# A change to a kernel

A Trainium2 kernel in raw Bass. Each change is traced through the code before it is run; then its result is given, and at the end why.

## The inputs

From the reference program:

~~~python
D_MODEL = 1024
BATCH = 1
SEQ = 512
DEPTH = 1
CHUNK = 64
CONV_CH = D_MODEL
CONV_WIDTH = 31
SG_WIDTH = D_MODEL
SG_HEADS = 8
SG_HEAD_DIM = SG_WIDTH // SG_HEADS
SG_BLOCK = 128
N_GROUPS = 4
EXPERTS_PER_GROUP = 8
N_EXPERTS = N_GROUPS * EXPERTS_PER_GROUP
TOP_K = 2
D_EXPERT = D_MODEL // 2
EXPERT_BLOCK = 256
IN_COLS = 2 * CONV_CH + 2 * SG_WIDTH + 2 * D_MODEL
EPS = 1e-6
N_HEADS_A = 8
HEAD_DIM_A = 64
N_IDX_HEADS = 16
IDX_DIM = 64
TOPK_MAX = 256
N_HEADS_B = 8
QK_NOPE_DIM = 64
QK_ROPE_DIM = 32
V_DIM_B = 64
Q_LORA = 384
KV_LORA = 256
D_MIX = N_HEADS_A * HEAD_DIM_A + N_HEADS_B * V_DIM_B
D_FF = 2816
ROPE_THETA = 10000.0
Q_BLOCK = 128
PROJ_SIZES = (
    N_HEADS_A * HEAD_DIM_A,
    HEAD_DIM_A,
    HEAD_DIM_A,
    N_IDX_HEADS * IDX_DIM,
    IDX_DIM,
    N_IDX_HEADS,
    Q_LORA,
    KV_LORA,
    QK_ROPE_DIM,
)
D_PROJ = sum(PROJ_SIZES)
_drawn_inputs = setup_inputs
def setup_inputs(seed=0):
    out = dict(first_inputs(seed))
    for name, value in second_inputs(seed + 1).items():
        if name != "x":
            out[name + "_2"] = value
    return out
def setup_inputs(seed=0):
    import zlib
    import numpy as np
    out = dict(_drawn_inputs(seed))
    spreads = {}
    factors = {'conv_ln_g': 2.897,
     'sg_ln_g': 3.708,
     'sg_ln_b': 3.307,
     'b_sg': 4.55,
     'b_router_group': 3.818,
     'b_router_expert': 4.312,
     'g_q_lat_2': 5.801,
     'g_kv_lat_2': 3.269,
     'g_ffn2_2': 3.158}
    for name, (base, spread) in spreads.items():
        noise = np.random.default_rng([zlib.crc32(name.encode()), seed]).standard_normal(out[name].shape)
        drawn = base * np.exp(spread * noise) if base else spread * noise
        out[name] = __import__('jax').numpy.asarray(drawn.astype(out[name].dtype))
    for name, factor in factors.items():
        out[name] = (out[name] * factor).astype(out[name].dtype)
    return out
~~~

## The kernel

This version passes the check below. Parts that the changes do not touch are left out, as marked.

~~~python
from contextlib import ExitStack
import numpy as np
import concourse.bass as bass
from concourse import mybir
P = 128
T = 512
TT = T // P
D = 1024
KT = D // P
EPS = 1e-6
CONV_W = 31
PAD = CONV_W - 1
# ... lines 13 to 21 left out
PASSES = (TOP * T) // CAP + EXPERTS
FF = 2816
FT = FF // P
HALF = D // 2
BIG = 1.0e5
NEG = -1.0e30
FAR = -3.0e38
MARK = -3.3e38
AWAY = 99.0
HA, HDA, HI, HB = 8, 64, 16, 8
NOPE, ROPE, VB = 64, 32, 64
# ... lines 33 to 38 stand in the diff
CK, CN = 2, 512
# ... lines 40 to 48 left out
C_WO, G_WO = 64, 16
C_UP = [72, 166]
G_UP = [18, 38]
N_UP = 11
C_DN = [116, 210]
G_DN = [29, 49]
C_MIX, G_MIX, N_MIX = 138, 31, 5
C_MO, G_MO = 158, 36
ROWS_G = (G_WO, G_DN[0], G_MO, G_DN[1])
TURNED = (19, 32, 39)
K_ID, K_ONE, K_UP, K_RA, K_RB = 0, 128, 256, 384, 512
K_CB = 640
K_IOTA = 1152
K_TOK = 1216
K_HALF = 1220
# ... lines 64 to 71 stand in the diff
    c[:, K_UP:K_UP + P] = p[:, None] < p[None, :]
    def rotation(starts, half):
        m = np.zeros((P, P), np.float32)
        for s in starts:
            for j in range(half):
                m[s + half + j, s + j] = -1
                m[s + j, s + half + j] = 1
        return m
# ... lines 80 to 87 left out
        return np.arange(T, dtype=np.float32)[None, :] * inv.astype(np.float32)[:, None]
    a = angles(HDA)[p % (HDA // 2)]
    c[:, K_CA:K_CA + T], c[:, K_SA:K_SA + T] = np.cos(a), np.sin(a)
    b = angles(ROPE)[p % (ROPE // 2)]
# ... lines 92 to 97 stand in the diff
        def sb(name, n, dt=F32):
            return ctx.enter_context(nc.sbuf_tensor(name, [P, n], dt))
        def sem(name):
            return ctx.enter_context(nc.semaphore(name))
        NR = GROUPS + EXPERTS
        const = sb("const", K_N)
# ... lines 104 to 120 left out
        whi_ = sb("w_hi", SPLIT * CK * CN, F32R)
        wlo_ = sb("w_lo", SPLIT * CK * CN, F32R)
        stat_mean = sb("stat_mean", T)
        stat_std = sb("stat_std", T)
        eps_col = eps_t[:, 0:1]
        sq_ = sb("sq", 2 * T)
        junk = sb("unused_squares", T)
        def tiles(t, n=T):
            return t[:, :].rearrange("p (k n) -> p k n", n=n)
        xT, sq = tiles(xT_), tiles(sq_)
        raw = raw_[:, :].rearrange("p (s k n) -> p s k n", s=RAW, k=CK)
        whi = whi_[:, :].rearrange("p (s k n) -> p s k n", s=SPLIT, k=CK)
        wlo = wlo_[:, :].rearrange("p (s k n) -> p s k n", s=SPLIT, k=CK)
# ... lines 134 to 157 left out
        with ExitStack() as c1:
            hhi_ = c1.enter_context(nc.sbuf_tensor("h_hi", [P, KT * T], F32R))
            hlo_ = c1.enter_context(nc.sbuf_tensor("h_lo", [P, KT * T], F32R))
            with nc.sbuf_tensor("arena1", [P, AR + 112], F32) as ar1:
                pass
            row_weight, small = ar1[:, AR:AR + PASSES + 4], ar1[:, AR + PASSES + 4:AR + 112]
            with ExitStack() as c2:
                ahi_ = c2.enter_context(nc.sbuf_tensor("act_hi", [P, FT * T], F32R))
                alo_ = c2.enter_context(nc.sbuf_tensor("act_lo", [P, FT * T], F32R))
                gated_ = c2.enter_context(nc.sbuf_tensor("gated", [P, 4 * T], F32))
            with ExitStack() as c3:
                c3.enter_context(nc.sbuf_tensor("branch_lead", [P, 8448], F32))
                shi_ = c3.enter_context(nc.sbuf_tensor("branch_hi", [P, KT * T], F32R))
                slo_ = c3.enter_context(nc.sbuf_tensor("branch_lo", [P, KT * T], F32R))
            with ExitStack() as c4:
# ... lines 173 to 179 stand in the diff
            pass
        hhi, hlo = tiles(hhi_), tiles(hlo_)
        ahi, alo = tiles(ahi_), tiles(alo_)
        shi, slo = tiles(shi_), tiles(slo_)
        ohi, olo = tiles(ohi_), tiles(olo_)
# ... lines 185 to 187 left out
        APW = PAD + T
# ... lines 189 to 217 left out
        psum = ctx.enter_context(nc.psum_tensor("psum", [P, 8, T], F32))
# ... lines 219 to 227 left out
        w_hi = sem("w_hi_ready")
        w_lo = sem("w_lo_ready")
        w_used = sem("w_used")
# ... lines 231 to 272 left out
        def group_read(eng, g):
            if g >= 0:
                eng.wait_ge(evac[g % 2], seen(g))
        chain = {"d": 0}
        def dlink(eng, ins):
            chain["d"] += 1
            ins.then_inc(dchain, 1)
            eng.wait_ge(dchain, chain["d"])
        cnt = dict.fromkeys(("sq_act", "sq_pe", "inverse"), 0)
        cnt["rsq"], cnt["rroot"], cnt["mean"] = 5 * TT, TT + 3, 3
        def square(eng, src, gain=1.0):
# ... lines 284 to 287 left out
        def squares(eng, src, tile_wait, n=KT, gain=None):
# ... lines 289 to 291 left out
        def sum_squares(eng, b, n=KT):
# ... lines 293 to 297 left out
        def root(eng, b, width=D):
# ... lines 299 to 309 left out
        def turn_half(eng, bt, half, ready=None):
# ... lines 311 to 353 left out
        def spread_read(eng, n, bt):
# ... lines 355 to 366 stand in the diff
                if k == spread_at:
                    spread(eng, n - 3, bt)
        def load_chunk(eng, c, slot, src, second=None, n2=0):
            if not isinstance(c, int) or c >= RAW:
                eng.wait_ge(w_lo, c - RAW + 1)
            if second is None:
                eng.dma_start(raw[:, slot, :, :], src).then_inc(w_raw[slot], 16)
# ... lines 374 to 401 stand in the diff
            mm.then_inc(w_used, 1)
        def mul_group(eng, c0, g, xh, xl, i=0, step=0):
# ... lines 404 to 487 left out
        def pool_block1(pool):
# ... lines 489 to 491 left out
            pool.wait_ge(sg_in, 48)
# ... lines 493 to 498 stand in the diff
            tiles_ = [(a, t) for t in range(TT) for a in range(CK)] if last else [(a, t) for a in range(CK) for t in range(TT)]
# ... lines 500 to 508 stand in the diff
        def pe_block1(pe):
# ... lines 510 to 627 left out
            for g in (G_WO, G_WO + 1):
                group_read(pe, g - 2)
# ... lines 630 to 636 stand in the diff
                        for q in range(4):
# ... lines 638 to 922 left out
        def residual_rows(dve, stage, half, used, scale=None, ts=range(TT)):
# ... lines 924 to 980 left out
        late = raw_[:, 2560:2560 + PASSES * EXPERTS].rearrange("p (n e) -> p n e", e=EXPERTS)
# ... lines 982 to 1375 left out
            pool.sem_inc(moe["done"], 1)
# ... lines 1377 to 1414 left out
        def pe_ffn(pe, j):
# ... lines 1416 to 1421 left out
            for half in range(2):
                g = G_DN[j] + half
# ... lines 1424 to 1430 stand in the diff
        def act_ffn(act, j):
# ... lines 1432 to 1482 left out
        def dve_ffn(dve, j):
# ... lines 1484 to 1557 left out
            for n in range(SPLIT, 2 * N_UP):
# ... lines 1559 to 1561 left out
                if n == N_UP + 3:
                    mean_of_first(dve, 8 * TT if j == 0 else 12 * TT)
# ... lines 1564 to 1580 stand in the diff
        w_uv = ar3[:, 11520:12544].rearrange("p (k n) -> p k n", k=2)
        kB = tiles(ar3[:, 12544:16640])
        vB = tiles(ar3[:, 16640:18688])
        qi = tiles(ar3[:, 18688:22784])
        qB = qi
# ... lines 1586 to 1626 stand in the diff
                slot = (C_MIX + k) % RAW
                sp.dma_start(raw[:, slot, :, dst:dst + n], wv[:, 2 * (k % 4):2 * (k % 4) + 2, src:src + n]).then_inc(s, 16)
            with nc.allow_non_contiguous_dma(reason="narrow columns"):
# ... lines 1630 to 1637 stand in the diff
                    load_chunk(sp, C_MIX + 4 * g + k, (C_MIX + k) % RAW, wv[:, 2 * k:2 * k + 2, c:c + CN])
            for k in range(12, 16):
                sp.wait_ge(w_lo, C_MIX + k - RAW + 1)
# ... lines 1641 to 1647 stand in the diff
                    sp.dma_start(part[:, k, :].rearrange("p (h f) -> p h f", f=NOPE),
                                 wkv[k][:, :, o:o + NOPE]).then_inc(mx["w_ukv_in"], 16)
            for k in range(4):
                load_chunk(sp, C_MIX + 16 + k, (C_MIX + k) % RAW, wv[:, 2 * k:2 * k + 2, C_QA:C_QA + CN])
# ... lines 1652 to 1668 stand in the diff
                lhs, rhs = qB[0:HQ, h, b * P:b * P + P], kB[0:HQ, h, 0:S]
# ... lines 1670 to 1677 left out
        def turn_p(pe, u):
# ... lines 1679 to 1683 left out
            for t in range(b + 1):
                mm = pe.transpose(psum[:, 2 + u % 2, t * P:t * P + P], p_buf[u % NP][:, t * P:t * P + P], ident)
# ... lines 1686 to 1693 stand in the diff
                    o = j * 64
                    lhs = vB[:, t, (h + j) * VB:(h + j + 1) * VB] if kind == "B" else kv_tok[:, t, 0:HDA]
                    mm = pe.matmul(psum[o:o + 64, 4 + h // 2, b * P:b * P + P], lhs, pT_buf[(u + j) % NT][:, t * P:t * P + P],
# ... lines 1697 to 1707 stand in the diff
                for t in range(TT):
                    mm = pe.transpose(psum[:, 7, t * P:t * P + P], mixb[:, KV, t * P:t * P + P], ident)
                mm.then_inc(mx["kv_t"], 1)
            def index_pair(p):
                q, b = idx_pairs[p]
# ... lines 1713 to 1721 stand in the diff
                    rows = slice(64 * j, 64 * j + 64)
# ... lines 1723 to 1729 stand in the diff
                    if k in (2, 4):
                        mm.then_inc(sq_u, 1)
            for c in range(4, 4 * N_MIX):
# ... lines 1733 to 1735 left out
                if c == 8:
# ... lines 1737 to 1754 stand in the diff
                if c == 17:
                    sum_latents()
            pe.wait_ge(mx["w_ukv_in"], 64)
            pe.wait_ge(mx["lat"], 5)
            for q in range(HB // 2):
# ... lines 1760 to 1791 stand in the diff
                elif u < len(units) and u % 2 == 0:
                    scores(pe, u)
                    scores(pe, u + 1)
                if 5 <= u < len(units) + 5:
# ... lines 1796 to 1814 stand in the diff
            square_half(act, 1, 1, (TT - 1,))
# ... lines 1816 to 1818 left out
            for k in range(3, 6):
# ... lines 1820 to 1826 stand in the diff
                    mx["kv_tok"], 1)
# ... lines 1828 to 1859 left out
            for h in range(HB):
                act.wait_ge(mx["k_nope"], h // 2 + 1)
                half = slice(h % 2 * NOPE, h % 2 * NOPE + NOPE)
                act.activation(kB[0:NOPE, h, :], psum[half, h // 2, :], ACT.Copy).then_inc(mx["k_nope_in"], 1)
# ... lines 1864 to 1872 stand in the diff
                act.activation(p_buf[u % NP][:, 0:P * (b + 1)], p_buf[u % NP][:, 0:P * (b + 1)], ACT.Exp,
# ... lines 1874 to 1879 left out
            def p_t(u):
                b = units[u][2]
                act.wait_ge(at_["p_t"], u + 1)
                if u >= NT:
# ... lines 1884 to 1893 stand in the diff
                if 1 <= u < len(units) + 1:
# ... lines 1895 to 1903 stand in the diff
                    square_half(act, 2, 0, range(TT))
# ... lines 1905 to 1922 stand in the diff
            def sine(r):
                kind = ropes[r][1]
                dve.wait_ge(mx["rot"], r + 1)
                if r >= 3:
                    dve.wait_ge(mx["rope"], r - 2)
# ... lines 1928 to 1942 stand in the diff
                        sine(r)
                    if r > rs[0]:
                        rotated(r - 1)
            def accumulate(q):
                if q == 0:
                    dve.wait_ge(mx["kv_tok"], 2)
                for j in range(2):
                    for i, b in enumerate((3, 2, 1)):
                        dve.wait_ge(mx["relu"], 3 * q + i + 1)
                        part, w = relu_of(q, b)[:, j, :], wi_tok[:, b, 2 * q + j:2 * q + j + 1]
                        if q == 0 and j == 0:
                            dve.tensor_scalar(sc[b], part, w, None, ALU.mult).then_inc(mx["acc"], 1)
                        else:
# ... lines 1956 to 1961 stand in the diff
# ... lines 1962 to 1966 left out
            for c in range(3, 20):
# ... lines 1968 to 1972 left out
# ... lines 1973 to 2023 stand in the diff
# ... lines 2024 to 2028 left out
                if u >= NP:
                    dve.wait_ge(at_["p_t"], u - NP + 1)
# ... lines 2031 to 2040 stand in the diff
                dve.reciprocal(p_inv[:, u % NP:u % NP + 1], p_sum[:, u % NP:u % NP + 1]).then_inc(at_["inverse"], 1)
            def divide(u):
# ... lines 2043 to 2049 stand in the diff
                if 2 <= u < len(units) + 2:
# ... lines 2051 to 2060 stand in the diff
                    residual_rows(dve, 2, 0, C_MO + 4)
# ... lines 2062 to 2066 left out
        def pool_mix(pool):
            pool.wait_ge(tables_in, 48)
            pool.wait_ge(w_used, C_MIX)
            for r in range(R_QA):
                group_read(pool, G_MIX + rot_group[r])
                if r >= 3:
                    pool.wait_ge(mx["rope"], r - 2)
                pool.tensor_tensor(cos_at(r), ropes[r][0], cos_of[ropes[r][1]], ALU.mult).then_inc(mx["cos"], 1)
# ... lines 2075 to 2088 stand in the diff
                p_u = p_buf[u % NP][:, 0:P * (b + 1)]
                pool.tensor_scalar(p_u, p_u, p_inv[:, u % NP:u % NP + 1], None, ALU.mult).then_inc(at_["p_pool"], 1)
# ... lines 2091 to 2179 left out
~~~

## The check

Each version is built for the chip and then run in the instruction-level simulator with its race detector on. The run must end, and the outputs must be finite and agree with the reference within bounds. A version can fail by a data race, a semaphore race, a deadlock, NaN or inf, wrong values, a read of memory that it has not written, or a refusal by the build. The simulator fills memory that was never written with NaN and refuses most reads of bytes that still belong to an earlier tile. The race detector takes semaphore waits and drains, with what follows from them, as order. Queue order serves between TensorE's matmuls and transposes, except in the row-tile case below; on another engine it does not order a compute instruction's write after an earlier compute instruction's read, whatever the distance. It also counts as data races, when nothing orders them, two engines on one PSUM bank and 32-partition quadrant, reads included; two matmuls from different row tiles of one tiling mode into one bank and quadrant; and two Pool instructions in which different Q7 cores both read or both write the same 16 partitions, the cores being counted from each operand's start partition. A wait on an engine's compute instruction covers its earlier compute instructions. Most reads of SBUF or PSUM bytes last written under another tensor's name are refused, padding included.

## Change 1, to the kernel above

~~~diff
--- before.py
+++ after.py
@@ -33,6 +33,7 @@
 QL, KVL = 384, 256
 C_QA, C_KA, C_VA, C_QI = 0, 512, 576, 640
 C_KI, C_WI, C_CQ, C_CKV, C_KR = 1664, 1728, 1744, 2128, 2384
+NARROW = 384
 TOPK = 128
 RAW, SPLIT = 4, 2
 WSLOTS = 3
@@ -64,8 +65,10 @@
 K_CA = 1224
 K_SA, K_CBT, K_SB = K_CA + T, K_CA + 2 * T, K_CA + 3 * T
 K_N = K_CA + 4 * T
+K_Q = K_N
+K_ALL = K_Q + P + 2 * T
 def constants():
-    c = np.zeros((P, K_N), np.float32)
+    c = np.zeros((P, K_ALL), np.float32)
     p = np.arange(P)
     c[:, K_ID:K_ID + P] = np.eye(P)
     c[:, K_ONE:K_ONE + P] = 1
@@ -92,6 +95,8 @@
     rope = ((p >= NOPE) & (p < NOPE + ROPE))[:, None]
     c[:, K_CBT:K_CBT + T] = np.where(rope, np.cos(b), 1)
     c[:, K_SB:K_SB + T] = np.where(rope, np.sin(b), 0)
+    c[:, K_Q:K_Q + P] = rotation(range(0, P, ROPE), ROPE // 2)
+    c[:, K_Q + P:K_Q + P + T], c[:, K_Q + P + T:K_ALL] = np.cos(b), np.sin(b)
     return c
 def program(nc, A, out):
     with ExitStack() as ctx:
@@ -173,7 +178,7 @@
                 c4.enter_context(nc.sbuf_tensor("attention_lead", [P, 8192], F32))
                 ohi_ = c4.enter_context(nc.sbuf_tensor("attention_hi", [P, KT * T], F32R))
                 c4.enter_context(nc.sbuf_tensor("attention_gap", [P, 256], F32))
-                olo_ = c4.enter_context(nc.sbuf_tensor("attention_lo", [P, KT * T], F32R))
+                olo_ = c4.enter_context(nc.sbuf_tensor("attention_lo", [P, KT * T // 2], F32R))
             with nc.sbuf_tensor("arena3", [P, AR], F32) as ar3:
                 pass
         with nc.sbuf_tensor("expert_input", [P, 2 * KT * T], F32) as hx_:
@@ -355,12 +360,12 @@
             eng.wait_ge(bc_r, n)
             eng.tensor_copy(stat_std[:, :], psum[:, bt, :]).then_inc(evac[(bt // 4) % 2], 1)
             eng.wait_ge(evac[(bt // 4) % 2], seen(TURNED[n - 1]) - 1)
-        def first_group(eng, c0, g, n, ready, spread_at):
+        def first_group(eng, c0, g, n, ready, spread_at, ms=range(4)):
             bt = 4 * ((g + 1) % 2)
             group_read(eng, g - 2)
             for k in range(4):
                 eng.wait_ge(lo_r, n * KT + max(2 if n == 4 else 4, 2 * k + 2))
-                mul_chunk(eng, c0, k, g, (2 * k, 2 * k + 1), hhi, hlo, k == 0, k == 3)
+                mul_chunk(eng, c0, k, g, (2 * k, 2 * k + 1), hhi, hlo, k == 0, k == 3, ms=ms)
                 if k == 0:
                     ready()
                     turn_half(eng, bt, 1)
@@ -374,28 +379,28 @@
             else:
                 eng.dma_start(raw[:, slot, :, 0:CN // 2], src).then_inc(w_raw[slot], 16)
                 eng.dma_start(raw[:, slot, :, CN // 2:CN], second).then_inc(w_raw2[slot], 16)
-        def split_hi(eng, c0, k, i=0, step=0, up=None):
+        def split_hi(eng, c0, k, i=0, step=0, up=None, n=CN):
             slot = (c0 + k) % RAW
             eng.wait_ge(w_raw[slot], 16 * ((c0 + k) // RAW + 1) + i * (16 * step // RAW))
             if up is not None:
                 eng.wait_ge(w_raw2[slot], 16 * (up // RAW + 1) + i * (16 * step // RAW))
             if step or c0 + k >= SPLIT:
                 eng.wait_ge(w_used, c0 + k - SPLIT + 1 + i * step)
-            eng.activation(whi[:, (c0 + k) % SPLIT, :, :], raw[:, slot, :, :], ACT.Copy).then_inc(w_hi, 1)
-        def split_lo(eng, c0, k, i=0, step=0):
+            eng.activation(whi[:, (c0 + k) % SPLIT, :, 0:n], raw[:, slot, :, 0:n], ACT.Copy).then_inc(w_hi, 1)
+        def split_lo(eng, c0, k, i=0, step=0, n=CN):
             slot, s = (c0 + k) % RAW, (c0 + k) % SPLIT
             eng.wait_ge(w_hi, c0 + k + 1 + i * step)
-            eng.tensor_tensor(wlo[:, s, :, :], raw[:, slot, :, :], whi[:, s, :, :].bitcast(F32),
+            eng.tensor_tensor(wlo[:, s, :, 0:n], raw[:, slot, :, 0:n], whi[:, s, :, 0:n].bitcast(F32),
                               ALU.subtract).then_inc(w_lo, 1)
         def mm3(eng, o, w_h, w_l, x_h, x_l, first, last):
             eng.matmul(o, w_h, x_h, start=first, stop=False)
             eng.matmul(o, w_h, x_l, start=False, stop=False)
             return eng.matmul(o, w_l, x_h, start=False, stop=last)
-        def mul_chunk(eng, c0, k, g, kts, xh, xl, first, last, i=0, step=0):
+        def mul_chunk(eng, c0, k, g, kts, xh, xl, first, last, i=0, step=0, ms=range(4)):
             s = (c0 + k) % SPLIT
             eng.wait_ge(w_lo, c0 + k + 1 + i * step)
             for a in range(CK):
-                for m in range(4):
+                for m in ms:
                     f = slice(m * P, m * P + P)
                     mm = mm3(eng, bank(g, m), whi[:, s, a, f], wlo[:, s, a, f], xh[:, kts[a], :], xl[:, kts[a], :],
                              first and a == 0, last and a == CK - 1)
@@ -493,6 +498,8 @@
             for t in range(TT):
                 pool.wait_ge(rn_r, t + 1)
                 pool.tensor_tensor(x_tok[:, t, :], x_tok[:, t, :], b_rows, ALU.add).then_inc(xb_r, 1)
+        def each(t, n=KT):
+            return [t[:, k, :] for k in range(n)]
         def mul_rows(eng, c, g, kts, xh, xl, first, last):
             s = c % SPLIT
             eng.wait_ge(w_lo, c + 1)
@@ -500,9 +507,9 @@
             for a, t in tiles_:
                 f = slice(t * P, t * P + P)
                 o, kt, end = bank(g, t), kts[a], last and a == CK - 1
-                eng.matmul(o, xh[:, kt, f], whi[:, s, a, :], start=(first and a == 0), stop=False)
-                eng.matmul(o, xl[:, kt, f], whi[:, s, a, :], start=False, stop=False)
-                mm = eng.matmul(o, xh[:, kt, f], wlo[:, s, a, :], start=False, stop=end)
+                eng.matmul(o, xh[kt][:, f], whi[:, s, a, :], start=(first and a == 0), stop=False)
+                eng.matmul(o, xl[kt][:, f], whi[:, s, a, :], start=False, stop=False)
+                mm = eng.matmul(o, xh[kt][:, f], wlo[:, s, a, :], start=False, stop=end)
                 if end and t < TT - 1:
                     mm.then_inc(row_done, 1)
             mm.then_inc(w_used, 1)
@@ -630,7 +637,7 @@
                 for k in range(4):
                     if g == G_WO:
                         pe.wait_ge(lo_r, 3 * KT + 2 * k + 2)
-                    mul_rows(pe, C_WO + 4 * (g - G_WO) + k, g, (2 * k, 2 * k + 1), hhi, hlo, k == 0, k == 3)
+                    mul_rows(pe, C_WO + 4 * (g - G_WO) + k, g, (2 * k, 2 * k + 1), each(hhi), each(hlo), k == 0, k == 3)
                     if g == G_WO + 1 and k == 1:
                         for t in range(TT):
                             x1_ready(pe, 0, t)
@@ -1424,7 +1431,8 @@
                 group_read(pe, g - 2)
                 for kp in range(N_UP):
                     pe.wait_ge(flo_r, N_UP * j + kp + 1)
-                    mul_rows(pe, C_DN[j] + N_UP * half + kp, g, (2 * kp, 2 * kp + 1), ahi, alo, kp == 0, kp == N_UP - 1)
+                    mul_rows(pe, C_DN[j] + N_UP * half + kp, g, (2 * kp, 2 * kp + 1), each(ahi, FT), each(alo, FT), kp == 0,
+                             kp == N_UP - 1)
                     if j == 0 and half == 1 and kp == 1:
                         group_read(pe, g - 1)
                         turn_half(pe, 4, 0)
@@ -1564,17 +1572,17 @@
                     if j == 0:
                         turned_low(dve, 5, 4, gain_of("g_mix_2"), range(4))
             if j == 0:
-                split_lo(dve, C_MIX, 0)
+                split_lo(dve, C_MIX, 0, n=NARROW)
                 residual_rows(dve, 1, 1, C_DN[0] + 2 * N_UP, 0.5)
         mx = {n: sem("mix_" + n) for n in (
             "w_uq_in", "w_ukv_in", "rot", "rot_read", "cos", "rope", "kv_t", "kv_tok", "idx", "relu", "acc",
-            "lat", "q", "q_raw", "q_rot", "q_rot_read", "q_cos", "q_rope", "k_nope", "k_nope_in", "k_pe", "v", "v_in",
+            "lat", "q", "q_raw", "q_nope", "q_nope_in", "q_rot", "q_rot_read", "q_cos", "q_rope", "q_in", "k_nope", "k_nope_in", "k_pe", "v", "v_in",
             "best", "marked", "hi", "lo")}
         at_ = {n: sem("att_" + n) for n in ("score", "max", "exp", "inverse", "p_pool", "p_act", "p_dve", "p_t", "p_t_in", "out")}
         kv_cols = [sem(f"mix_columns_in{k}") for k in range(4)]
         qa = tiles(ar3[:, 0:2048])
         mixb = tiles(ar3[:, 2048:6144])
-        KA, KI, KV, CKV, CQ = 0, 1, 2, 3, 5
+        KK, KV, CKV, CQ = 1, 2, 3, 5
         kz = tiles(ar3[:, 6144:8192])
         w_uq = ar3[:, 8192:10496].rearrange("p (k n) -> p k n", k=3)
         w_uk = ar3[:, 10496:11520].rearrange("p (k n) -> p k n", k=2)
@@ -1586,41 +1594,53 @@
         sc_at = {1: 22784, 2: 23040, 3: 23424}
         sc = {b: ar3[:, o:o + P * (b + 1)] for b, o in sc_at.items()}
         pr = tiles(ar3[:, 23936:25472])
-        p_buf = [pr[:, 0, :], pr[:, 1, :], pr[:, 2, :], mixb[:, KI, :]] + [mixb[:, CQ + k, :] for k in range(3)]
+        p_buf = [pr[:, 0, :], pr[:, 1, :], pr[:, 2, :], mixb[:, KK, :]] + [mixb[:, CQ + k, :] for k in range(3)]
         pT_buf = [sq[:, 0, :], sq[:, 1, :], mixb[:, CKV, :], mixb[:, CKV + 1, :]]
         NP, NT = len(p_buf), len(pT_buf)
         neg_max, p_sum, p_inv = (stat_mean[:, o:o + NP] for o in (32, 48, 64))
         wi_tok = ar3[:, 25472:25536].rearrange("p (t h) -> p t h", h=HI)
         kv_tok = ar3[:, 2048:2560].rearrange("p (t f) -> p t f", f=P)
         best = stat_mean[:, 0:24].rearrange("p (b e) -> p b e", e=8)
-        ropes = [(mixb[:, KI, :], "A", (2, 3)), (mixb[:, KA, :], "A", (0, 1)), (mixb[:, KV, :], "B", None)]
-        ropes += [(qi[:, k, :], "A", None) for k in range(8)] + [(qa[:, k, :], "A", None) for k in range(4)]
-        R_KI, R_KA, R_KV, R_QI, R_QA = 1, 2, 3, 3, 11
+        ropes = [(mixb[:, KK, :], "A"), (mixb[:, KV, :], "B")]
+        ropes += [(qi[:, k, :], "A") for k in range(8)] + [(qa[:, k, :], "A") for k in range(4)]
+        R_KV, R_QI, R_QA = 2, 2, 10
         rot_of = {"A": const[:, K_RA:K_RA + P], "B": const[:, K_RB:K_RB + P]}
         cos_of = {"A": const[:, K_CA:K_CA + T], "B": const[:, K_CBT:K_CBT + T]}
         sin_of = {"A": const[:, K_SA:K_SA + T], "B": const[:, K_SB:K_SB + T]}
         HQ = NOPE + ROPE
+        after_groups = hx_
+        q_rope = after_groups[:, 0:1024].rearrange("p (r n) -> p r n", n=T)
+        q_cos, q_sin = after_groups[:, 1024:1536], after_groups[:, 1536:2048]
+        q_turn = after_groups[:, 2048:2048 + P]
+        q_pr = after_groups[:, 2560:3584].rearrange("p (r n) -> p r n", n=T)
         def cos_at(r):
             return cosb[:, r % 3, :] if r < R_QA else ropes[r][0]
         pe_rows = slice(NOPE, HQ)
-        rot_bank = [4, 5, 6] + [0, 1, 2, 3] + [4, 5, 6, 7] + [0, 1, 2, 3]
-        rot_group = [0] * 3 + [1] * 4 + [2] * 4 + [4] * 4
+        rot_bank = [4, 5] + [0, 1, 2, 3] + [4, 5, 6, 7] + [4, 5, 6, 7]
+        rot_group = [0] * 2 + [1] * 4 + [2] * 4 + [4] * 4
         cosb = tiles(ar3[:, 17152:18688])
         lat_sq = [sq[:, 0, :], sq[:, 1, :]] + [cosb[:, k, :] for k in range(3)]
-        lat_root = [junk[:, :], stat_mean[:, :]]
+        lat_root = [junk[:, :], pr[:, 0, :]]
         relu_at = {3: 0, 2: 1024, 1: 1792}
         def relu_of(q, b):
             o = 12544 + 2304 * (q % 2) + relu_at[b]
             return ar3[:, o:o + 2 * P * (b + 1)].rearrange("p (j n) -> p j n", j=2)
         idx_pairs = [(q, b) for q in range(HI // 2) for b in (3, 2, 1)]
-        phase_of = [0] * 3 + [4] * 3 + [0] * 2
-        idx_after = {9: (0,), 10: (1, 2), 13: (3,), 14: (4, 5), 16: (6, 7)}
+        phase_of = [0] * 4 + [4] * 4
+        idx_after = {9: (0, 1), 10: (2, 3), 13: (4, 5), 14: (6, 7)}
         N_IDX = len(idx_pairs)
         units = [("B", 2 * q + j, b) for q in range(HB // 2) for b in range(TT) for j in range(2)]
         units += [("A", h, b) for b in range(TT) for h in range(HA)]
         NB = HB * TT
+        MO_K = (2, 3, 0, 1)
+        part_done = [8 * q + 8 for q in range(4)] + [NB + 8 * TT - 6 + 2 * q for q in range(4)]
+        part_at = {8 * q + 16: q for q in range(4)}
+        part_at.update({NB + 8 * TT + 2 * q: 4 + q for q in range(3)})
+        olo_k = each(olo, 4) + [hlo[:, 4 + k, :] for k in range(4)]
+        def out_tile(n):
+            return 4 + n if n < 4 else n - 4
         ROUNDS = TOPK // 8
-        EARLY, MID, LATE = 5, 4, 7
+        AMONG, STEPS, BEHIND = (15, 16, 17, 18, 19), 6, 42
         def sp_mix(sp):
             wv = A["w_in_2"].rearrange("o (k p) n -> p (o k) n", p=P)
             def cols(k, dst, src, n, s):
@@ -1630,8 +1650,8 @@
                 for k in range(4):
                     sp.wait_ge(w_lo, C_MIX + k - RAW + 1)
                     cols(k, 0, C_KA, 64, w_raw[(C_MIX + k) % RAW])
-                    for dst, src, n in ((64, C_KA, 64), (128, C_KI, 64), (192, C_KI, 64), (256, C_VA, 64),
-                                        (320, C_KR, ROPE), (352, C_WI, HI), (368, C_WI, HI), (384, C_CKV, P)):
+                    for dst, src, n in ((64, C_KI, 64), (128, C_VA, 64), (192, C_KR, ROPE), (224, C_WI, 2 * HI),
+                                        (256, C_CKV, P)):
                         cols(k, dst, src, n, kv_cols[k % 4])
             for g, c in ((1, C_QI), (2, C_QI + CN)):
                 for k in range(4):
@@ -1641,7 +1661,12 @@
                 cols(k, 0, C_CKV + P, P, w_raw[(C_MIX + k) % RAW])
                 cols(k, P, C_CQ, QL, kv_cols[k % 4])
             sp.wait_ge(w_used, C_MIX)
-            sp.dma_start(w_uq, A["w_uq_2"].rearrange("o (k p) n -> p (o k) n", p=P)).then_inc(mx["w_uq_in"], 16)
+            wuq = A["w_uq_2"].rearrange("o (k p) (h f) -> (o k) p h f", p=P, f=HQ)
+            for k in range(3):
+                sp.dma_start(w_uq[:, k, 0:HB * NOPE].rearrange("p (h f) -> p h f", f=NOPE),
+                             wuq[k][:, :, 0:NOPE]).then_inc(mx["w_uq_in"], 16)
+                sp.dma_start(w_uq[:, k, HB * NOPE:HB * HQ].rearrange("p (h f) -> p h f", f=ROPE),
+                             wuq[k][:, :, NOPE:HQ]).then_inc(mx["w_uq_in"], 16)
             wkv = A["w_ukv_2"].rearrange("o (k p) (h f) -> (o k) p h f", p=P, f=P)
             for k in range(2):
                 for part, o in ((w_uk, 0), (w_uv, NOPE)):
@@ -1652,17 +1677,23 @@
             wo = A["w_out_2"].rearrange("o (k p) n -> p (o k) n", p=P)
             for g in range(2):
                 for k in range(4):
-                    load_chunk(sp, C_MO + 4 * g + k, (C_MO + k) % RAW, wo[:, 2 * k:2 * k + 2, CN * g:CN * g + CN])
+                    load_chunk(sp, C_MO + 4 * g + k, (C_MO + k) % RAW,
+                               wo[:, 2 * MO_K[k]:2 * MO_K[k] + 2, CN * g:CN * g + CN])
+                    if g == 1 and k == 1:
+                        sp.wait_ge(w_used, C_MIX + 20)
+                        sp.dma_start(q_turn, A["consts"][:, K_Q:K_Q + P]).then_inc(mx["q_in"], 16)
+                        sp.dma_start(after_groups[:, 1024:2048], A["consts"][:, K_Q + P:K_ALL]).then_inc(mx["q_in"], 16)
         def scores(pe, u):
             kind, h, b = units[u]
             S = P * (b + 1)
             if u == 0:
                 pe.wait_ge(mx["v_in"], TT)
-                pe.wait_ge(mx["q_rot_read"], HB)
-                pe.wait_ge(mx["rot_read"], len(ropes))
+                pe.wait_ge(mx["q_nope_in"], HB)
                 pe.wait_ge(mx["k_pe"], HB)
             if kind == "B" and b == 0:
                 pe.wait_ge(mx["q_rope"], h + 1)
+            if u == NB:
+                pe.wait_ge(mx["rope"], len(ropes))
             if u >= 2:
                 pe.wait_ge(at_["max"], u - 1)
             if kind == "B":
@@ -1686,8 +1717,10 @@
             mm.then_inc(at_["p_t"], 1)
         def weigh(pe, u):
             kind, h, b = units[u]
-            if u == NB:
-                pe.wait_ge(mx["lo"], 1)
+            if kind == "A" and b == 0:
+                pe.wait_ge(mx["lo"], h // 2 + 1)
+            if u == 0:
+                pe.wait_ge(mx["q_rot_read"], 2)
             pe.wait_ge(at_["p_t_in"], u + 2)
             for t in range(b + 1):
                 for j in range(2):
@@ -1697,11 +1730,11 @@
                                    start=(t == 0), stop=(t == b))
             mm.then_inc(at_["out"], 2)
         def pe_mix(pe):
-            first_group(pe, C_MIX, G_MIX, 5, lambda: group_read(pe, G_DN[0] + 1), 2)
+            first_group(pe, C_MIX, G_MIX, 5, lambda: group_read(pe, G_DN[0] + 1), 2, range(3))
             def rotate_rows(rs):
                 group_read(pe, G_MIX + rot_group[rs[0]])
                 for r in rs:
-                    src, kind, _ = ropes[r]
+                    src, kind = ropes[r]
                     pe.matmul(psum[:, rot_bank[r], :], rot_of[kind], src, start=True, stop=True).then_inc(mx["rot"], 1)
             def turn_kv():
                 pe.wait_ge(mx["rope"], R_KV)
@@ -1713,9 +1746,7 @@
                 S = P * (b + 1)
                 if b == 3:
                     pe.wait_ge(mx["rope"], R_QI + q + 1)
-                    pe.wait_ge(mx["rot_read"], R_QI + (4 if q < 3 else 8))
-                    if q == 6:
-                        group_read(pe, G_MIX + 3)
+                    pe.wait_ge(mx["rot_read"], R_QI + (4 if q < 4 else 8))
                 if p >= 2:
                     pe.wait_ge(mx["relu"], p - 1)
                 for j in range(2):
@@ -1723,7 +1754,6 @@
                     pe.matmul(psum[:, phase_of[q] + 2 * (p % 2) + j, 0:S], qi[rows, q, b * P:b * P + P],
                               kz[rows, 2 + j, 0:S], start=True, stop=True).then_inc(mx["idx"], 1)
             def sum_latents():
-                pe.wait_ge(mx["relu"], N_IDX)
                 for k in range(5):
                     pe.wait_ge(sq_r, k + 1)
                     mm = pe.matmul(psum[:, k // 3, :], ones, lat_sq[k], start=(k in (0, 3)), stop=(k in (2, 4)))
@@ -1737,18 +1767,18 @@
                     pe.wait_ge(mx["rot_read"], R_KV)
                     pe.wait_ge(mx["kv_tok"], 2)
                 if c == 12:
-                    pe.wait_ge(mx["relu"], 9)
+                    pe.wait_ge(mx["relu"], 12)
                 if c == 16:
-                    pe.wait_ge(mx["relu"], 18)
+                    pe.wait_ge(mx["relu"], N_IDX)
                 mul_chunk(pe, C_MIX + 4 * (c // 4), k, g, (2 * k, 2 * k + 1), hhi, hlo, k == 0, k == 3)
                 if c == 4:
-                    rotate_rows(range(0, 3))
+                    rotate_rows(range(0, 2))
                 if c == 6:
                     turn_kv()
                 if c == 8:
-                    rotate_rows(range(3, 7))
+                    rotate_rows(range(2, 6))
                 if c == 12:
-                    rotate_rows(range(7, 11))
+                    rotate_rows(range(6, 10))
                 for q in idx_after.get(c, ()):
                     for p in range(3 * q, 3 * q + 3):
                         index_pair(p)
@@ -1760,32 +1790,30 @@
                 for k in range(2):
                     mm = pe.matmul(psum[:, q, :], w_uk[:, k, q * P:q * P + P], mixb[:, CKV + k, :], start=(k == 0), stop=(k == 1))
                 mm.then_inc(mx["k_nope"], 1)
+            rotate_rows(range(R_QA, len(ropes)))
             for t in range(TT):
                 pe.wait_ge(mx["k_nope_in"], 2 * t + 2)
                 for k in range(2):
                     mm = pe.matmul(psum[:, t, :], mixb[:, CKV + k, t * P:t * P + P], w_uv[:, k, :], start=(k == 0),
                                    stop=(k == 1))
                 mm.then_inc(mx["v"], 1)
-            pe.wait_ge(mx["w_uq_in"], 16)
-            group_read(pe, G_MIX + 4)
-            def rotate(h):
-                pe.wait_ge(mx["q_raw"], h + 1)
-                if h >= 2:
-                    pe.wait_ge(mx["q_rot_read"], h - 1)
-                pe.matmul(psum[0:HQ, 6 + h % 2, :], const[0:HQ, K_RB:K_RB + HQ], qB[0:HQ, h, :], start=True,
-                          stop=True).then_inc(mx["q_rot"], 1)
-            for h in range(HB):
-                if h >= 2:
-                    pe.wait_ge(mx["q_raw"], h - 1)
+            pe.wait_ge(mx["w_uq_in"], 96)
+            pe.wait_ge(mx["rot_read"], len(ropes))
+            for r in range(2):
                 for k in range(3):
-                    mm = pe.matmul(psum[0:HQ, 4 + h % 2, :], w_uq[:, k, h * HQ:h * HQ + HQ], mixb[:, CQ + k, :],
+                    mm = pe.matmul(psum[:, 4 + r, :], w_uq[:, k, HB * NOPE + P * r:HB * NOPE + P * r + P], mixb[:, CQ + k, :],
                                    start=(k == 0), stop=(k == 2))
                 mm.then_inc(mx["q"], 1)
-                if h:
-                    rotate(h - 1)
-            rotate(HB - 1)
             pe.wait_ge(mx["v_in"], TT)
-            rotate_rows(range(11, 15))
+            for q in range(HB // 2):
+                for k in range(3):
+                    mm = pe.matmul(psum[:, q, :], w_uq[:, k, q * P:q * P + P], mixb[:, CQ + k, :], start=(k == 0),
+                                   stop=(k == 2))
+                mm.then_inc(mx["q_nope"], 1)
+                if q < 2:
+                    pe.wait_ge(mx["q_raw"], q + 1)
+                    pe.wait_ge(mx["q_in"], 32)
+                    pe.matmul(psum[:, 6 + q, :], q_turn, q_rope[:, q, :], start=True, stop=True).then_inc(mx["q_rot"], 1)
             for u in range(len(units) + 6):
                 if u < NB:
                     scores(pe, u)
@@ -1796,19 +1824,21 @@
                     turn_p(pe, u - 5)
                 if u >= 7 and u % 2 == 1:
                     weigh(pe, u - 7)
-            pe.wait_ge(mx["lo"], 2)
             for half in range(2):
                 group_read(pe, G_MO + half - 2)
                 for k in range(4):
-                    mul_rows(pe, C_MO + 4 * half + k, G_MO + half, (2 * k, 2 * k + 1), ohi, olo, k == 0, k == 3)
+                    if half == 0:
+                        pe.wait_ge(mx["lo"], (4, 4, 6, 8)[k])
+                    kts = (2 * MO_K[k], 2 * MO_K[k] + 1)
+                    mul_rows(pe, C_MO + 4 * half + k, G_MO + half, kts, each(ohi), olo_k, k == 0, k == 3)
                     if half == 1 and k == 0:
                         group_read(pe, G_MO)
                         turn_half(pe, 0, 0)
         def act_mix(act):
             def mix_hi(k):
                 if k < 4 or 12 <= k < 16:
-                    act.wait_ge(kv_cols[k % 4], 16 * 8 if k < 4 else 16 * 9)
-                split_hi(act, C_MIX, k)
+                    act.wait_ge(kv_cols[k % 4], 16 * 5 if k < 4 else 16 * 6)
+                split_hi(act, C_MIX, k, n=NARROW if k < 4 else CN)
             mix_hi(0)
             square_half(act, 1, 1, range(TT - 1))
             mix_hi(1)
@@ -1820,7 +1850,6 @@
                 mix_hi(k)
             def rows_of_kv():
                 act.wait_ge(mx["kv_t"], 1)
-                act.wait_ge(mx["rope"], R_KA)
                 kv_ps = psum[:, 7, :].rearrange("p (t f) -> p t f", f=P)
                 act.activation(kv_tok, kv_ps, ACT.Copy).then_inc(mx["kv_tok"], 1)
                 act.activation(wi_tok, kv_ps[:, :, HQ:HQ + HI], ACT.Copy, scale=float(HI * 64) ** -0.5).then_inc(
@@ -1864,9 +1893,13 @@
             for t in range(TT):
                 act.wait_ge(mx["v"], t + 1)
                 act.activation(vB[:, t, :], psum[:, t, :], ACT.Copy).then_inc(mx["v_in"], 1)
+            for r in range(2):
+                act.wait_ge(mx["q"], r + 1)
+                act.activation(q_rope[:, r, :], psum[:, 4 + r, :], ACT.Copy).then_inc(mx["q_raw"], 1)
             for h in range(HB):
-                act.wait_ge(mx["q"], h + 1)
-                act.activation(qB[0:HQ, h, :], psum[0:HQ, 4 + h % 2, :], ACT.Copy).then_inc(mx["q_raw"], 1)
+                act.wait_ge(mx["q_nope"], h // 2 + 1)
+                half = slice(h % 2 * NOPE, h % 2 * NOPE + NOPE)
+                act.activation(qB[0:NOPE, h, :], psum[half, h // 2, :], ACT.Copy).then_inc(mx["q_nope_in"], 1)
             def exp(u):
                 b = units[u][2]
                 act.wait_ge(at_["max"], u + 1)
@@ -1884,10 +1917,9 @@
                     act.wait_ge(at_["out"], u - NT + 1)
                 act.activation(pT_buf[u % NT][:, 0:P * (b + 1)], psum[:, 2 + u % 2, 0:P * (b + 1)], ACT.Copy).then_inc(
                     at_["p_t_in"], 1)
-            def high(n, k):
-                act.wait_ge(at_["out"], n)
-                act.activation(ohi_[:, k * T:(k + 4) * T], psum[:, 4:8, :].rearrange("p b n -> p (b n)"),
-                               ACT.Copy).then_inc(mx["hi"], 1)
+            def high(n):
+                act.wait_ge(at_["out"], part_done[n])
+                act.activation(ohi[:, out_tile(n), :], psum[:, 4 + n % 4, :], ACT.Copy).then_inc(mx["hi"], 1)
             for u in range(len(units) + 5):
                 if u >= 5:
                     p_t(u - 5)
@@ -1895,9 +1927,9 @@
                     exp(u - 1)
                 if u % 2 == 0 and 4 <= u < NB + 4:
                     divide(u - 3)
-                if u == NB + 5:
-                    high(NB, 4)
-            high(len(units), 0)
+                if u in part_at:
+                    high(part_at[u])
+            high(7)
             for k in range(SPLIT, 8):
                 split_hi(act, C_MO, k)
                 if k == 5:
@@ -1905,18 +1937,18 @@
                 if k == 6:
                     turned_high(act, 6, 0, gain_of("g_ffn2_2"), range(4))
         def dve_mix(dve):
-            dsts = [ar3[:, 2048:4096], ar3[:, 18688:20736], ar3[:, 20736:22784], ar3[:, 4096:6144], ar3[:, 0:2048]]
+            dsts = [ar3[:, 2560:4096], ar3[:, 18688:20736], ar3[:, 20736:22784], ar3[:, 4096:6144], ar3[:, 0:2048]]
             def read_group(g):
                 dve.wait_ge(w_used, C_MIX + 4 * g + 4)
-                b = 4 * ((G_MIX + g) % 2)
-                dve.tensor_tensor(tiles(dsts[g]), psum[:, b:b + 4, :],
-                                  stat_std[:, :].unsqueeze(1).to_broadcast([P, 4, T]), ALU.mult).then_inc(
+                b, n = 4 * ((G_MIX + g) % 2), 4 if g else NARROW // P
+                dve.tensor_tensor(tiles(dsts[g]), psum[:, b:b + n, :],
+                                  stat_std[:, :].unsqueeze(1).to_broadcast([P, n, T]), ALU.mult).then_inc(
                     evac[(G_MIX + g) % 2], 1)
-            split_lo(dve, C_MIX, 1)
+            split_lo(dve, C_MIX, 1, n=NARROW)
             invert_roots(dve, 2 * TT + 5, 2)
-            split_lo(dve, C_MIX, 2)
+            split_lo(dve, C_MIX, 2, n=NARROW)
             turned_low(dve, 5, 0, gain_of("g_mix_2"), range(4, KT))
-            split_lo(dve, C_MIX, 3)
+            split_lo(dve, C_MIX, 3, n=NARROW)
             spread_read(dve, 2, 0)
             split_lo(dve, C_MIX, 4)
             split_lo(dve, C_MIX, 5)
@@ -1928,15 +1960,16 @@
                 dve.tensor_tensor(pr[:, r % 3, :], psum[:, rot_bank[r], :], sin_of[kind], ALU.mult).then_inc(
                     mx["rot_read"], 1)
             def rotated(r):
-                src, kind, halves = ropes[r]
+                src = ropes[r][0]
                 dve.wait_ge(mx["rot_read"], r + 1)
                 dve.wait_ge(mx["cos"], r + 1)
-                if halves is None:
+                if r:
                     dve.tensor_tensor(src, cos_at(r), pr[:, r % 3, :], ALU.add).then_inc(mx["rope"], 1)
-                else:
-                    dve.tensor_tensor(kz[0:64, halves[0], :], cos_at(r)[0:64], pr[0:64, r % 3, :], ALU.add)
-                    dve.tensor_tensor(kz[64:P, halves[1], :], cos_at(r)[64:P], pr[64:P, r % 3, :], ALU.add).then_inc(
-                        mx["rope"], 1)
+                    return
+                for i in range(4):
+                    a, b = slice(64 * (i // 2), 64 * (i // 2) + 64), slice(64 * (i % 2), 64 * (i % 2) + 64)
+                    ins = dve.tensor_tensor(kz[b, i, :], cos_at(r)[a], pr[a, r % 3, :], ALU.add)
+                ins.then_inc(mx["rope"], 1)
             def rope(rs):
                 for r in range(rs[0], rs[-1] + 2):
                     if r <= rs[-1]:
@@ -1956,6 +1989,29 @@
                             dve.wait_ge(mx["acc"], 6 * q + 3 * j + i - 2)
                             dve.scalar_tensor_tensor(out=sc[b], in0=part, scalar=w, in1=sc[b], op0=ALU.mult,
                                                      op1=ALU.add).then_inc(mx["acc"], 1)
+            triangle = const[:, K_CB + 384:K_CB + 512]
+            def mask_corners():
+                dve.wait_ge(mx["acc"], 2 * N_IDX)
+                for b in (1, 2, 3):
+                    dlink(dve, dve.tensor_tensor(sc[b][:, b * P:b * P + P], sc[b][:, b * P:b * P + P], triangle, ALU.add))
+            def choose(i):
+                r, b = i // 6, i % 3 + 1
+                if i % 6 < 3:
+                    if r:
+                        dve.wait_ge(mx["marked"], 3 * r - 3 + b)
+                    dve.max(best[:, b - 1, :], sc[b]).then_inc(mx["best"], 1)
+                    return
+                dve.wait_ge(mx["best"], 3 * r + b)
+                dve.match_replace(sc[b], best[:, b - 1, :], sc[b], MARK).then_inc(mx["marked"], 1)
+                if r == ROUNDS - 1:
+                    dve.wait_ge(mx["marked"], 3 * r + b)
+                    dlink(dve, dve.tensor_scalar(sc[b], sc[b], MARK, NEG, ALU.not_equal, ALU.mult))
+            done = 0
+            def choose_to(n):
+                nonlocal done
+                while done < n:
+                    choose(done)
+                    done += 1
             def latents():
                 group_read(dve, G_MIX + 3)
                 for n, (name, first, k_n) in enumerate((("g_q_lat_2", CQ, 3), ("g_kv_lat_2", CKV, 2))):
@@ -1973,51 +2029,31 @@
                 if c % 4 == 3:
                     read_group(c // 4)
                 if c == 4:
-                    rope(range(0, 3))
+                    rope(range(0, 2))
                 if c == 8:
-                    rope(range(3, 7))
+                    rope(range(2, 6))
                 if c == 12:
-                    rope(range(7, 11))
+                    rope(range(6, 10))
                 for q in idx_after.get(c, ()):
                     accumulate(q)
                 if c == 17:
                     latents()
-            triangle = const[:, K_CB + 384:K_CB + 512]
-            dve.wait_ge(mx["acc"], 2 * N_IDX)
-            dve.wait_ge(mx["lat"], 5)
-            for b in (1, 2, 3):
-                dlink(dve, dve.tensor_tensor(sc[b][:, b * P:b * P + P], sc[b][:, b * P:b * P + P], triangle, ALU.add))
-            def choose(r):
-                for b in (1, 2, 3):
-                    dve.max(best[:, b - 1, :], sc[b]).then_inc(mx["best"], 1)
-                for b in (1, 2, 3):
-                    dve.wait_ge(mx["best"], 3 * r + b)
-                    dve.match_replace(sc[b], best[:, b - 1, :], sc[b], MARK).then_inc(mx["marked"], 1)
-                dve.wait_ge(mx["marked"], 3 * r + 3)
-                if r == ROUNDS - 1:
-                    for b in (1, 2, 3):
-                        dlink(dve, dve.tensor_scalar(sc[b], sc[b], MARK, NEG, ALU.not_equal, ALU.mult))
-            done = 0
-            def choose_to(n):
-                nonlocal done
-                while done < n:
-                    choose(done)
-                    done += 1
-            choose_to(EARLY)
-            for h in range(HB):
-                dve.wait_ge(mx["q_rot"], h + 1)
-                if h >= 3:
-                    dve.wait_ge(mx["q_rope"], h - 2)
-                dve.tensor_tensor(pr[pe_rows, h % 3, :], psum[pe_rows, 6 + h % 2, :], sin_of["B"][pe_rows],
-                                  ALU.mult).then_inc(mx["q_rot_read"], 1)
-                dve.wait_ge(mx["q_rot_read"], h + 1)
-                dve.wait_ge(mx["q_cos"], h + 1)
-                dve.tensor_tensor(qB[pe_rows, h, :], qB[pe_rows, h, :], pr[pe_rows, h % 3, :], ALU.add).then_inc(
-                    mx["q_rope"], 1)
-                choose_to(EARLY + (h + 1) * MID // HB)
-            rope(range(11, 15))
+                if c in AMONG:
+                    if c == AMONG[0]:
+                        mask_corners()
+                    choose_to(STEPS * (c - AMONG[0] + 1))
+            rope(range(R_QA, len(ropes)))
+            choose_to(BEHIND)
+            for r in range(2):
+                dve.wait_ge(mx["q_rot"], r + 1)
+                dve.tensor_tensor(q_pr[:, r, :], psum[:, 6 + r, :], q_sin, ALU.mult).then_inc(mx["q_rot_read"], 1)
+                choose_to(BEHIND + 3 * r + 3)
+                dve.wait_ge(mx["q_rot_read"], r + 1)
+                dve.wait_ge(mx["q_cos"], r + 1)
+                for h in range(4 * r, 4 * r + 4):
+                    j = slice(ROPE * (h % 4), ROPE * (h % 4) + ROPE)
+                    dve.tensor_tensor(qB[pe_rows, h, :], q_rope[j, r, :], q_pr[j, r, :], ALU.add).then_inc(mx["q_rope"], 1)
             dve.wait_ge(mx["rope"], len(ropes))
-            dve.wait_ge(mx["q_rope"], HB)
             def softmax_in(u):
                 kind, h, b = units[u]
                 S = P * (b + 1)
@@ -2031,10 +2067,9 @@
                 dve.tensor_tensor_reduce(out=p_buf[u % NP][:, 0:S], in0=psum[:, u % 2, 0:S], in1=bias, op0=ALU.add,
                                          op1=ALU.min, scale=-scale, scalar=-FAR,
                                          accum_out=neg_max[:, u % NP:u % NP + 1]).then_inc(at_["max"], 1)
-            def low(k, n):
-                dve.wait_ge(mx["hi"], n)
-                part = slice(k * T, (k + 4) * T)
-                dve.tensor_tensor(olo_[:, part], psum[:, 4:8, :].rearrange("p b n -> p (b n)"), ohi_[:, part].bitcast(F32),
+            def low(n):
+                dve.wait_ge(mx["hi"], n + 1)
+                dve.tensor_tensor(olo_k[out_tile(n)], psum[:, 4 + n % 4, :], ohi[:, out_tile(n), :].bitcast(F32),
                                   ALU.subtract).then_inc(mx["lo"], 1)
             def invert(u):
                 dve.wait_ge(at_["exp"], u + 1)
@@ -2043,7 +2078,7 @@
                 dve.wait_ge(at_["inverse"], u + 1)
                 part = p_buf[u % NP][:, 0:P * (units[u][2] + 1)]
                 dve.tensor_scalar(part, part, p_inv[:, u % NP:u % NP + 1], None, ALU.mult).then_inc(at_["p_dve"], 1)
-            choose_to(ROUNDS - LATE)
+            late = 6 * ROUNDS - BEHIND - 6
             for u in range(len(units) + 3):
                 if u < len(units):
                     softmax_in(u)
@@ -2051,10 +2086,11 @@
                     invert(u - 2)
                 if u % 2 == 0 and u >= NB + 4:
                     divide(u - 3)
-                choose_to(ROUNDS - LATE + LATE * min(u + 1, NB) // NB)
-                if u == NB + 5:
-                    low(4, 1)
-            low(0, 2)
+                choose_to(BEHIND + 6 + late * min(u + 1, NB) // NB)
+                if u - 1 in part_at:
+                    low(part_at[u - 1])
+            for n in range(5, 8):
+                low(n)
             for k in range(SPLIT, 8):
                 split_lo(dve, C_MO, k)
                 if k == 4:
@@ -2075,14 +2111,15 @@
             pool.wait_ge(mx["acc"], 2 * N_IDX)
             for h in range(HB):
                 pool.tensor_copy(kB[pe_rows, h, :], mixb[pe_rows, KV, :]).then_inc(mx["k_pe"], 1)
-            for h in range(HB):
-                pool.wait_ge(mx["q_rot"], h + 1)
-                pool.tensor_tensor(qB[pe_rows, h, :], qB[pe_rows, h, :], cos_of["B"][pe_rows], ALU.mult).then_inc(
-                    mx["q_cos"], 1)
-            pool.wait_ge(mx["q_cos"], HB)
+            pool.wait_ge(mx["k_pe"], HB)
             for r in range(R_QA, len(ropes)):
                 pool.wait_ge(mx["rot"], r + 1)
                 pool.tensor_tensor(cos_at(r), ropes[r][0], cos_of[ropes[r][1]], ALU.mult).then_inc(mx["cos"], 1)
+            pool.wait_ge(mx["cos"], len(ropes))
+            pool.wait_ge(mx["q_in"], 32)
+            for r in range(2):
+                pool.wait_ge(mx["q_rot"], r + 1)
+                pool.tensor_tensor(q_rope[:, r, :], q_rope[:, r, :], q_cos, ALU.mult).then_inc(mx["q_cos"], 1)
             for u in range(0, len(units), 2):
                 b = units[u][2]
                 pool.wait_ge(at_["inverse"], u + 1)
~~~

### Trace

1. The hunks in order.
- `NARROW = 384`.
- `K_ALL` adds a 128-column turn matrix and two 512-column tables to the DRAM constants.
- `attention_lo` halves to 2048 columns.
- `first_group`, `split_hi`, `split_lo` and `mul_chunk` take a width.
- `mul_rows` takes lists of tiles.
- The first mix group shrinks to three banks; `KK` holds keys and index keys together.
- `q_rope`, `q_cos`, `q_sin`, `q_turn`, `q_pr` live in `hx_`.
- Rotation banks, `phase_of` and `idx_after` move; `lat_root[1]` becomes `pr[:, 0, :]`.
- `w_uq` is loaded as six DMAs.
- The query projection becomes two rope banks and four nope banks.
- `high`/`low` work per bank, with half the low parts in `hlo`.
- Top-k becomes single steps, and Pool's tail is reordered.

2. Narrow group. SP issues one `cols` on `w_raw` and five on `kv_cols` for k<4; ACT waits `16 * 5`. Chunks 12 to 15 add one, giving `16 * 6`. The columns are KA 0-63, KI 64-127, VA 128-191, KR 192-223, WI 224-255, CKV 256-383. Does anyone use stale columns 384-511 of `whi`? `ms=range(3)` reads only up to 383, all four splits carry `n=NARROW`, and `read_group(0)` reads banks 4 to 6 into `ar3[:, 2560:4096]`, three tiles. The extra 16 WI columns are real CQ columns, and `kv_ps[:, :, 96:112]` still picks WI.

3. `kv_tok` is tile 0 of `mixb`, which `read_group(0)` no longer writes, so dropping the `R_KA` wait loses nothing. Tile 4 and CQ 5-7 come from group 3.

4. Rotation. r=0 is KK in bank 4, r=1 KV in bank 5. `rotated(0)` makes four adds: i=0,1 put KA on rows 0 and 64 of `kz` 0,1; i=2,3 put KI in `kz` 2,3. The two SBUF inputs share a start partition, so the VectorE quadrant hazard in the Trainium skill does not arise. The increment on the last add covers the earlier ones. `turn_kv` waits rope 2, the KV row.

5. Index pairs. q=0..3 use banks 0-3 after rot_read 6 while group 2 fills 4-7. q=4..7 use banks 4-7 after rot_read 10 while group 3 fills 0-3. c=12 waits relu 12, and c=16 waits relu 24. Rope needs are 3..6 at c=9,10 and 7..10 at c=13,14, supplied at c=8 and c=12. Could two q at c=9 jam? `relu_of` has two slots, so q=0,1 need no accumulation, and q=2 needs q=0. ACT's relu lines are left out, so their interleaving cannot be checked fully.

6. Latents. Does `pr[:, 0, :]` collide with rotation? Its last earlier use is r=9 at DVE c=12, before the group 3 read that feeds the squares. Its next use is r=12, whose `rot` wait follows PE's `lat` 5. Both sides are ordered. `best` in `stat_mean` is now free from c=15.

7. Top-k. `mask_corners` waits acc 48 = 8*2*3. `choose(i)`: i=0..2 max, i=3..5 replace; i=6 waits marked 1, and i=95 waits best 48, then marked 48. Steps are 30 among the chunks, 42 behind, 48 after the two rope rounds, and `late` = 48 ends at u=31. Unit 32 is the first of kind A, so the scores are masked by then.

8. `hx_` bytes. It is opened after `c1` closes, so columns 0-4095 should lie on `h_hi` and 4096-8191 on `h_lo`. The new views end at 3584. SP writes after `w_used >= C_MIX + 20`, when all group reads of `hhi` are finished. ACT's `q_rope` write waits `q`, issued by PE after those matmuls, and TensorE completes in order. Each later read uses the `hx_` name: PE after `q_raw` and `q_in` 32, Pool after `q_rot`, DVE after `q_rot`, which carries `q_in`.

9. Could SP's placement deadlock? The two table DMAs follow load C_MO+5, which waits w_lo 160, chunks C_MO and C_MO+1 split. The final loops start at `SPLIT` = 2, so those two splits lie in earlier, left-out lines; the DVE chunk loop to c=19 is the likely home. The next load, C_MO+6, would wait for the late splits, but it stands after the tables. The printed lines show no cycle.

10. Query path. Six `w_uq` DMAs give 96, as waited. PE waits rot_read 14 before banks 4 and 5; ACT copies, PE turns into 6 and 7. Nope heads fill 0-3 after `v_in` 4, and `scores(0)` waits `q_nope_in` 8. `weigh(0)` waits `q_rot_read` 2, freeing 6 and 7; banks 4 and 5 are free through ACT's later `p_t_in`. DVE writes rows 64-95 of `qB` from rows 32j with equal input starts, and `scores` waits `q_rope` h+1. Pool copies start at partition 64, the next operations at 0; `k_pe` 8 stands between them, which answers the check's rule on different Q7 cores that both read or both write the same 16 partitions.

11. Outputs. B part q waits out 8q+8 at ACT u=16,24,32,40; DVE `low` runs at 17,25,33,41. PE overwrites bank 4 at iteration 39 after lo 1, bank 7 at 45 after lo 4, and DVE u=41 needs only scores issued at 40. A parts wait 58,60,62,64; ACT handles 64,66,68 then 7; DVE handles u=65, then 5,6,7. No cycle appears.

12. Bytes of the parts. `ohi` tiles 4-7 cover `ar3` 10240-12288, weights already used. The halved `olo` covers 12544-14592, `kB` heads 0-3, written only after all B scores. The other low parts go to `hlo` 4-7, at `hx_` 6144 and up, clear of the views. The printed `turned_high(act, 6, 0, ...)` takes `range(4)`; the second-half turn is issued by PE after all output rows.

13. Output product. `MO_K` gives tiles 4,5 then 6,7, 0,1, 2,3, with lo waits 4,4,6,8; the loads use the same order. Does starting at lo 4 expose banks 0-3 to late score reads? `weigh(62)` waits p_t_in 64, and ACT's last copy follows exp 63, which waited max 64. Banks 0-3 are therefore read out. Half 1 uses banks 4-7 after lo 8.

14. The constants load into `const` is left out. `const` stays `K_N` wide while DRAM is `K_ALL`; a whole-tensor load would mismatch in shape, a sliced one would not. `tables_in` 48 suggests several slices, without proving it. Left-out uses of removed names cannot be checked either.

15. No fault follows from the printed lines. The riskiest access is the rope workspace over `h_hi`, closed by `sp.wait_ge(w_used, C_MIX + 20)` and PE's `q_in` 32 wait. Residual doubt lies in the left-out constant load, ACT's relu lines and the early output splits. The forecast is a pass.

Verdict before the run: it passes the check (chance of passing: 75 in 100).

### Result

The version passed the check. It also gave the right result on a Trainium2 chip.

## Why change 1 passed

A near version read memory that it had not written, or went out of bounds:

~~~text
RuntimeError: Attempt to read data for sbuf tensor attention_hi (id: 41) accessed memory that's potentially conflicting with
  - arena3 (line 182, 
~~~

From that version to this one:

~~~diff
--- before.py
+++ after.py
@@ -1636,5 +1636,5 @@
         part_done = [8 * q + 8 for q in range(4)] + [NB + 8 * TT - 6 + 2 * q for q in range(4)]
         part_at = {8 * q + 16: q for q in range(4)}
-        part_at.update({NB + 8 * TT + 3 + 2 * q: 4 + q for q in range(2)})
+        part_at.update({NB + 8 * TT + 2 * q: 4 + q for q in range(3)})
         olo_k = each(olo, 4) + [hlo[:, 4 + k, :] for k in range(4)]
         def out_tile(n):
@@ -1930,5 +1930,4 @@
                 if u in part_at:
                     high(part_at[u])
-            high(6)
             high(7)
             for k in range(SPLIT, 8):
~~~

The easiest break was the schedule of the last four output tiles. ACT's loop is `for u in range(len(units) + 5)`: 64 units, so u ends at 68. `part_at.update({NB + 8 * TT + 2 * q: 4 + q for q in range(3)})` gives keys 64, 66 and 68, all reached, and `high(7)` follows. Every `ohi` tile is written and `hi` reaches 8.

DVE's loop ends at 66, so `if u - 1 in part_at` fires at u = 65 for `low(4)`; `for n in range(5, 8)` does the rest.

The near version's keys were 67 and 69. ACT never reaches 69, so `high(5)` was never issued, while `high(6)` and `high(7)` were. Tile `out_tile(5)` = 1 of `attention_hi` still held arena3 bytes. The increment from 6 raised `hi` to 6, so `low(5)`, waiting for 6, passed and read that tile: the likely refused read, since the message names only the tensors. DVE also skipped `low(4)`, as its loop reached neither 68 nor 70. The later wait of `low(7)` for `hi` 8 would then have hung (not run).

The deciding rule is the check's: most reads of SBUF or PSUM bytes last written under another tensor's name are refused. A count wait does not tell which tile was written.

The trace in hindsight. Step 11 decided it: "ACT handles 64,66,68 then 7; DVE handles u=65, then 5,6,7" is correct, though it does not write down the loop ends 68 and 66.

One clause there is false: "DVE u=41 needs only scores issued at 40". It also waits for `exp` 40 in `invert(39)` and for `hi` 4 in `low(3)`; ACT supplies both at u = 40, after PE iteration 40 and before PE's lo 4 wait at 45, so no cycle follows.

Steps 5, 9 and 14 rested on left-out lines: the relu interleaving, the early output splits and the constant load. Step 12 also rested on an unprinted turn. The pass settles those doubts for this version.

To carry over. When a drain of output tiles is moved into a pipelined loop through a table of trip numbers, check each key against the loop's last trip on every engine that uses it. Then check that each tile is written once, since a counting semaphore can be satisfied by the wrong tiles.
